# A change to a kernel

A Trainium2 kernel in raw Bass for eight cores. Each change is traced through the code before it is run; then its result is given, and at the end why.

## The inputs

From the reference program:

~~~python
D_MODEL = 1024
BATCH = 1
SEQ = 512
DEPTH = 1
SSD_EXPAND = 2
SSD_D_INNER = SSD_EXPAND * D_MODEL
SSD_HEAD_DIM = 64
SSD_HEADS = SSD_D_INNER // SSD_HEAD_DIM
SSD_GROUPS = 4
SSD_HEADS_PER_GROUP = SSD_HEADS // SSD_GROUPS
SSD_STATE = 128
SSD_CONV = 4
SSD_CHUNK = 128
SSD_BC = SSD_GROUPS * SSD_STATE
SSD_XBC = SSD_D_INNER + 2 * SSD_BC
SSD_IN = SSD_D_INNER + SSD_XBC + SSD_HEADS
SGU_WIDTH = D_MODEL
SGU_GROUPS = 8
SGU_GROUP_DIM = SGU_WIDTH // SGU_GROUPS
SGU_CHUNK = 128
SGU_IN = 2 * SGU_WIDTH
N_BRANCH = 2
GATE_IN = N_BRANCH * D_MODEL
IN_COLS = SSD_IN + SGU_IN + GATE_IN
MIX_WIDTH = SSD_D_INNER + SGU_WIDTH
D_FF = 2816
FFN_CONV = 3
NORM_EPS = 1e-6
LN_EPS = 1e-5
kernel_name = "hybrid_ssd_sgu_convffn_block"
~~~

The reference program's inputs, by name, type and shape, before any split over the cores:

~~~text
x: float32 [1, 512, 1024]
norm1_w: float32 [1, 1024]
w_in: float32 [1, 1024, 9248]
b_gate: float32 [1, 2048]
conv_a_w: float32 [1, 4, 3072]
conv_a_b: float32 [1, 3072]
dt_bias: float32 [1, 32]
a_log: float32 [1, 32]
d_skip: float32 [1, 32]
ssd_norm_w: float32 [1, 2048]
uv_b: float32 [1, 2048]
v_ln_w: float32 [1, 1024]
v_ln_b: float32 [1, 1024]
w_spatial: float32 [1, 8, 128, 128]
b_spatial: float32 [1, 8, 128]
w_branch: float32 [1, 3072, 1024]
w_out: float32 [1, 1024, 1024]
norm2_w: float32 [1, 1024]
w_up: float32 [1, 1024, 5632]
conv_f_w: float32 [1, 3, 5632]
conv_f_b: float32 [1, 5632]
w_down: float32 [1, 2816, 1024]
final_norm_w: float32 [1024]
~~~

## The kernel

This version passes the check below. Parts that the changes do not touch are left out, as marked.

~~~python
from contextlib import ExitStack
import numpy as np
import concourse.bass as bass
from concourse import mybir
F32 = mybir.dt.float32
F32R = mybir.dt.float32r
ALU = mybir.AluOpType
ACT = mybir.ActivationFunctionType
CORES = 8
P = 128
W = 512
D = 1024
S = 512
NT = S // P
KD = D // P
DI = 2048
NH, HD, NG = 32, 64, 4
# ... lines 18 to 20 left out
KF = FF // P
# ... lines 22 to 24 left out
ROWS = OWN + HALO
WIN = S - ROWS
CW = ROWS + 4
# ... lines 28 to 31 left out
BLOCK4 = 4 * ROWS
NORM_EPS, LN_EPS = 1e-6, 1e-5
Z0, X0, B0, C0, DT0 = 0, DI, 2 * DI, 2 * DI + 512, 2 * DI + 1024
# ... lines 35 to 38 left out
C_CFB = C_CFW + 132
C_UB = C_CFB + 44
C_GA, C_GB, C_SKIP = C_UB + 8, C_UB + 16, C_UB + 24
# ... lines 42 to 50 stand in the diff
ORDER += [f"down{FG - 2}", f"down{FG - 1}"]
U = {name: n for n, name in enumerate(ORDER)}
NU = len(ORDER)
SPLIT = ["B0", "B1"] + [f"X{j}{half}" for j in range(NG) for half in range(2)] + ["V00", "V01", "V10", "V11"]
WARM_UP = 9
FIRST, SECOND = slice(0, 2 * W), slice(2 * W, 4 * W)
QUARTERS = [slice(i * W, (i + 1) * W) for i in range(4)]
# ... lines 58 to 70 stand in the diff
        self.eng, self.sem, self.k = eng, sem, 0
    def mark(self, ins):
# ... lines 73 to 79 left out
def build_program(nc):
# ... lines 81 to 94 left out
    with ExitStack() as ctx:
        def sb(name, shape, dt=F32):
            return ctx.enter_context(nc.sbuf_tensor(name, shape, dt))
        def sem(name):
            return ctx.enter_context(nc.semaphore(name))
# ... lines 100 to 106 left out
        ident = sb("ident", [P, P])
        upto = sb("upto", [P, P])
        after = sb("after", [P, P])
# ... lines 110 to 127 left out
        xs = sb("xs", [P, 4, S])
        xw = sb("xw", [P, PT, W])
        bc = sb("bc", [P, PT, NG, ROWS])
        seg = sb("seg", [P, NH * ROWS])
# ... lines 132 to 138 left out
        ys = sb("ys", [P, 3, 4, ROWS])
# ... lines 140 to 142 left out
        ut = sb("ut", [P, KD, ROWS])
        ga = sb("ga", [P, KD, ROWS])
        gb = sb("gb", [P, KD, ROWS])
        pacc = sb("pacc", [P, KD, ROWS])
# ... lines 147 to 164 left out
        mt, ht, n2, xt, sqh, ul, qu = (eight(late_part(KD * ROWS)) for _ in range(7))
        row_diag = late_part(ROWS)[0:ROWS, :]
        y_diag = late_part(ROWS)[0:ROWS, :]
# ... lines 168 to 182 left out
        rows_of = lambda k: nwin[:, k, CW - ROWS:CW]
# ... lines 184 to 187 left out
        narrow = ctx.enter_context(nc.psum_tensor("narrow", [P, 2, W], F32))
        aux = ctx.enter_context(nc.psum_tensor("aux", [P, 2, W], F32))
        ssq_bank = narrow[:, 0, 0:2 * NT + 2].rearrange("p (t i) -> p t i", i=2)
        rb_bank = narrow[:, 1, :]
        bank = lambda job: aux[:, J[job] % 2, :]
        bank4 = lambda job: four(bank(job)[:, 0:BLOCK4])
        nbank = lambda g: narrow[:, NARROW.index(g) % 2, :]
        nbank4 = lambda g: four(nbank(g)[:, 0:BLOCK4])
# ... lines 196 to 199 left out
        quarters_used, units_done = sem("quarters_used"), sem("units_done")
        wide_free = [sem(f"wide_free{i}") for i in range(4)]
        narrow_free = [sem(f"narrow_free{i}") for i in range(2)]
        aux_ready = sem("aux_ready")
# ... lines 204 to 216 left out
        scaled, first_tap, conv_ready, silu_ready = (sem("scaled"), sem("first_tap"), sem("conv_ready"),
                                                     sem("silu_ready"))
        skip_ready = sem("skip_ready")
        cwin_ready, m_ready = sem("cwin_ready"), sem("m_ready")
# ... lines 221 to 227 stand in the diff
        down_done, down_moved = sem("down_done"), sem("down_moved")
        out_sq, out_sum, weighted, stored = sem("out_sq"), sem("out_sum"), sem("weighted"), sem("stored")
        final = [sem(f"final{c}") for c in range(2)]
        dve_steps, pool_steps = sem("dve_steps"), sem("pool_steps")
        def wait_loaded(eng, u, kk=0):
            if u < 2:
                eng.wait_ge(quarter_in[4 * u + kk], 16)
            else:
                eng.wait_ge(loaded[u % LOADS], 16 * (u // LOADS + (1 if u % LOADS > 1 else 0)))
# ... lines 237 to 242 left out
        def wait_bank(eng, job):
            eng.wait_ge(aux_ready, J[job] + 1)
        def wait_end(eng, group):
            eng.wait_ge(units_done, ENDS[group] + 1)
        free_bank = lambda job: aux_free[J[job] % 2]
        free_narrow = lambda g: narrow_free[NARROW.index(g) % 2]
        def wait_freed(eng, job):
            eng.wait_ge(free_bank(job), J[job] // 2 + 1)
        def wait_taken(eng, group):
            eng.wait_ge(free_narrow(group), NARROW.index(group) // 2 + 1)
# ... lines 253 to 257 left out
        def _(sp_eng):
            sp_eng.dma_start(par[:, :], chan).then_inc(par_in, 16)
            for u in range(NU):
# ... lines 261 to 267 left out
                elif u >= HALVED:
                    sp_eng.dma_start(loaded_unit(u)[:, FIRST], units[u, :, FIRST]).then_inc(half_in[u - HALVED], 16)
                    sp_eng.dma_start(loaded_unit(u)[:, SECOND], units[u, :, SECOND]).then_inc(loaded[u % LOADS], 16)
                else:
                    sp_eng.dma_start(loaded_unit(u), units[u]).then_inc(loaded[u % LOADS], 16)
                if u == 0:
                    sp_eng.dma_start(wdt, w_dt).then_inc(wdt_in, 16)
                if u == 1:
                    sp_eng.dma_start(valid[:, :], valid_in).then_inc(small_in, 16)
                    sp_eng.dma_start(flat(heads), heads_in.rearrange("a n -> (a n)")
# ... lines 278 to 284 stand in the diff
                    sp_eng.dma_start(sp2.rearrange("p g t -> p (g t)"), sp_in[1, 0:64]).then_inc(late_in, 16)
                    sp_eng.dma_start(bsp.rearrange("p g t -> p (g t)"),
                                     sb_in.partition_broadcast(P)).then_inc(late_in, 16)
                if u == U["V11"] + LOADS:
                    sp_eng.dma_start(xt.rearrange("p g t -> p (g t)"), x_win).then_inc(xt_in, 16)
                if u == U["pb00"] + LOADS:
                    wait_bank(sp_eng, f"off{NG - 1}")
# ... lines 292 to 347 left out
        def _(act):
            A = nc.scalar.activation
            GELU = ACT.Gelu_apprx_tanh
            nxt = [0]
            def hi_to(last):
                while nxt[0] < min(last, 4 * len(SPLIT)):
                    q = nxt[0]
                    u, kk = U[SPLIT[q // 4]], q % 4
                    if q >= HIGHS:
                        wait_quarter_used(act, q - HIGHS)
                    wait_loaded(act, u, kk)
                    A(high(q), loaded_unit(u)[:, QUARTERS[kk]], ACT.Copy).then_inc(hi_ready, 1)
                    nxt[0] += 1
            col = lambda c: par[:, c:c + 1]
            def first_taps(n, tile):
                if n >= 2:
                    wait_bank(act, f"xt{n - 2}{PT}")
                    act.wait_ge(skip_ready, n - 1)
                elif n == 1:
                    wait_bank(act, f"cb{PT}")
                for f in range(4):
# ... lines 369 to 376 stand in the diff
            A(warm[:, :], minus_half[:, 0:1], ACT.Copy)
            hi_to(1)
            act.wait_ge(par_in, 16)
            for k in range(KD):
                act.wait_ge(x_in[k], 16)
                A(th(k, 0, S), xk(k), ACT.Copy, scale=col(C_N1 + k)).then_inc(t1_hi, 1)
                hi_to(min(k + 2, 6))
                if 0 < k <= POOL_SQUARES:
                    A(sq(k - 1), xk(k - 1), ACT.Square).then_inc(squares, 1)
# ... lines 386 to 393 left out
            def z_rows(j):
                wait_end(act, f"z{j}")
                if j >= 2:
                    act.wait_ge(ys_ready, j - 1)
                    act.wait_ge(y_sq, j - 1)
                A(zs[:, j % 2, :, :], nbank4(f"z{j}"), ACT.Silu).then_inc(free_narrow(f"z{j}"), 1)
            def per_channel(name, c, dst, bias, function):
                g = f"{name}{c}"
                wait_end(act, g)
                for f in range(4):
# ... lines 404 to 438 stand in the diff
                    act.wait_ge(ys_ready, 1)
                elif j > 1:
                    act.wait_ge(sq_added, j - 1)
                A(decay[:, :, :], bank4(f"e{j}"), ACT.Exp).then_inc(free_bank(f"e{j}"), 1)
            def square_y(j):
                act.wait_ge(gated, j + 1)
                A((decay if j else sqacc)[:, :, :], zs[:, j % 2, :, :], ACT.Square).then_inc(y_sq, 1)
# ... lines 446 to 451 stand in the diff
                    per_channel("gb", 0, gb, C_GB, ACT.Sigmoid)
                    per_channel("gb", 1, gb, C_GB, ACT.Sigmoid)
# ... lines 454 to 469 stand in the diff
                cut = slice(c * W, (c + 1) * W)
                act.wait_ge(units_done, U[f"V{c}1"] + 1)
                if c == 0:
                    act.wait_ge(m_ready, NG)
                A(vb[:, cut], wide[64:P, 2 * c + 1, :], ACT.Copy).then_inc(vb_low, 1)
                for i, v in enumerate((va, vb)):
                    act.wait_ge(v_sum, 2 * c + i + 1)
                    A(v[:, cut], v[:, cut], GELU).then_inc(wide_free[2 * c + i], 1)
# ... lines 478 to 485 stand in the diff
            square_h(0)
            square_h(1)
            wait_bank(act, "hrow")
            A(row_scale, bank("hrow")[:, 0:ROWS], ACT.Copy).then_inc(rows_ready, 1)
            for i in range(FG):
                act.wait_ge(f_conv, i + 1)
                A(cv[:, i % 2, 0:2, :], cv[:, i % 2, 0:2, :], ACT.Silu).then_inc(f_silu, 1)
            for c in range(2):
                act.wait_ge(down_done, c + 1)
                A(down_low[:, c * W:(c + 1) * W], wide[OWN:2 * OWN, c, :], ACT.Copy).then_inc(down_moved, 1)
# ... lines 496 to 504 left out
        def _(dve):
# ... lines 506 to 508 left out
            def lo_to(last):
                while nxt[0] < min(last, 4 * len(SPLIT)):
                    q = nxt[0]
                    u, part = U[SPLIT[q // 4]], QUARTERS[q % 4]
                    dve.wait_ge(hi_ready, q + 1)
                    V.tensor_tensor(low_unit(u)[:, part], loaded_unit(u)[:, part], high(q).bitcast(F32),
                                    ALU.subtract).then_inc(lo_ready, 1)
                    nxt[0] += 1
# ... lines 517 to 549 left out
            for k in range(KD):
                V.scalar_tensor_tensor(nwin[:, k, :], xk(k)[:, S - CW:S], col(C_N1 + k), rb[:, S - CW:S], ALU.mult,
                                       ALU.mult).then_inc(rows_normed, 1)
            lo_to(11)
            def norm_rows(n, u):
# ... lines 555 to 563 stand in the diff
                                dve.wait_ge(first_tap, 4 * n + f + 1)
                            else:
                                st.wait(last[f])
                            ins = V.scalar_tensor_tensor(xs[:, f, back:S], wide[:, f, 0:S - back],
                                                         col(C_CAW + 24 * (3 - back) + tile + f), xs[:, f, back:S],
                                                         ALU.mult, ALU.add)
                            if back < 3:
                                last[f] = st.mark(ins)
                            else:
                                ins.then_inc(conv_ready, 1)
# ... lines 574 to 582 left out
            for i in range(1, 4):
                ins = V.tensor_tensor(dpre, parts[:, :, i, :], dpre, ALU.add)
                if i < 3:
                    st.link(ins)
                else:
                    ins.then_inc(free_bank("dtt"), 1)
            wait_freed(dve, "dtt")
            V.scalar_tensor_tensor(du, dpre, -1.0, dpre, ALU.mult, ALU.min).then_inc(dt_pre, 1)
            lo_to(13)
            wait_end(dve, "C")
            cps = nbank("C")[:, 0:4 * CW].rearrange("p (f n) -> p f n", f=4)
            last = [None] * 4
            def c_tap(tap):
                for f in range(4):
# ... lines 597 to 600 left out
                    else:
                        st.wait(last[f])
# ... lines 603 to 605 left out
                    else:
                        ins.then_inc(free_narrow("C"), 1)
            c_tap(3)
            c_tap(2)
            dve.wait_ge(dt_exp, 1)
            V.tensor_scalar(du, dex, 1.0, None, ALU.add).then_inc(dt_one, 1)
            c_tap(1)
            c_tap(0)
            dve.wait_ge(dt_one, 1)
            st.link(V.scalar_tensor_tensor(dex, du, 1.0, dex, ALU.subtract, ALU.subtract))
            st.link(V.reciprocal(adt[:, :, :], du))
            st.link(V.tensor_tensor(adt[:, :, :], adt[:, :, :], dex, ALU.mult))
            lo_to(14)
            dve.wait_ge(dt_ln, 1)
            st.link(V.tensor_tensor(dln, dln, adt[:, :, :], ALU.subtract))
            st.link(V.scalar_tensor_tensor(dt[:, :, :], dpre, 0.0, dln, ALU.max, ALU.add))
            st.link(V.tensor_tensor(dt[:, :, :], dt[:, :, :],
                                    valid[:, 0:NT].unsqueeze(2).to_broadcast([P, NT, NH]), ALU.mult))
# ... lines 624 to 636 stand in the diff
                dve.wait_ge(silu_ready, 4 * j + 8)
                if j:
                    dve.wait_ge(ys_ready, j)
                V.tensor_tensor(skipped[:, :, :], xs[:, :, WIN:S], cols(C_SKIP + 4 * j), ALU.mult).then_inc(skip_ready, 1)
            def turned_x(j, t):
                wait_bank(dve, f"xt{j}{t}")
                if t == 0 and j:
                    wait_bank(dve, f"off{j - 1}")
                if t == PT and j:
                    wait_bank(dve, f"yd{j - 1}")
                if t == 0 and j == 0:
                    dve.wait_ge(wgt_ready, 1)
                w = (wgt[:, t, j * HG:(j + 1) * HG] if t < PT else dt[:, PT, j * HG:(j + 1) * HG])
                V.tensor_tensor(by_head(xw[:, t, :] if t < PT else xwin[:, :]), by_head(bank(f"xt{j}{t}")),
                                per_head(w, P), ALU.mult).then_inc(free_bank(f"xt{j}{t}"), 1)
            def scan(j):
# ... lines 653 to 657 left out
                V.tensor_tensor(decay[:, :, :], bank4(f"off{j}"), decay[:, :, :],
                                ALU.mult).then_inc(free_bank(f"off{j}"), 1)
                st.wait(k1)
                wait_freed(dve, f"off{j}")
                V.tensor_tensor(tmp[:, :, :], tmp[:, :, :], decay[:, :, :], ALU.add).then_inc(free_bank(f"yd{j}"), 1)
                wait_freed(dve, f"yd{j}")
                wait_taken(dve, f"z{j}")
# ... lines 665 to 671 stand in the diff
                dve.wait_ge(y_sq, j + 1)
                if j > 1:
# ... lines 674 to 705 stand in the diff
                if c == 0:
                    dve.wait_ge(m_ready, NG)
                    dve.wait_ge(bias_in_place, 16)
                V.scalar_tensor_tensor(va[:, cut], wide[:, 2 * c, :], rst[:, PT:PT + 1], v_bias[:, cut], ALU.mult,
                                       ALU.add).then_inc(v_sum, 1)
                dve.wait_ge(vb_low, c + 1)
                st.link(V.tensor_tensor(vb[:, cut], wide[0:64, 2 * c + 1, :], vb[:, cut], ALU.add))
                V.scalar_tensor_tensor(vb[:, cut], vb[:, cut], rst[0:64, NT:NT + 1], v_bias[0:64, cut], ALU.mult,
                                       ALU.add).then_inc(v_sum, 1)
            two_tiles = ((va, P), (vb, 64))
            def v_stats(c):
                for i, (v, n) in enumerate(two_tiles):
# ... lines 718 to 731 stand in the diff
            st.wait(v_stats(1))
            for i, (v, n) in enumerate(two_tiles):
# ... lines 734 to 747 stand in the diff
                st.link(V.tensor_tensor(half(qu, c), half(qu, c), half(bsp, c), ALU.add))
                k = st.mark(V.tensor_tensor(half(qu, c), half(qu, c), half(ut, c), ALU.mult))
            st.wait(k)
            def gated_mix(c):
                wait_bank(dve, f"mix{c}")
# ... lines 753 to 782 stand in the diff
                wait_end(dve, f"wo{c}")
                V.tensor_tensor(half(ht, c), nbank4(f"wo{c}"), half(xt, c), ALU.add).then_inc(h_done, 1)
                dve.wait_ge(h_done, c + 1)
                V.tensor_tensor(half(n2, c), half(ht, c), cols(C_N2 + 4 * c), ALU.mult).then_inc(free_narrow(f"wo{c}"), 1)
            wait_bank(dve, "hsq")
            V.tensor_scalar(msy[0:ROWS, 3:4], bank("hsq")[0:ROWS, 0:1], 1.0 / D, NORM_EPS, ALU.mult,
                            ALU.add).then_inc(free_bank("hsq"), 1)
            dve.wait_ge(rst_ready, 4)
            st.link(V.tensor_tensor(rsy[0:ROWS, 5:6], rsy[0:ROWS, 3:4], valid[0:ROWS, NT:NT + 1], ALU.mult))
            V.tensor_scalar(row_diag, ident[0:ROWS, 0:ROWS], rsy[0:ROWS, 5:6], None, ALU.mult).then_inc(r2_ready, 1)
            dve.wait_ge(rows_ready, 1)
            def conv_up(i):
# ... lines 795 to 797 left out
                per_channel = lambda c: (par[:, c:c + 2 * KF].rearrange("p (a k) -> p a k", a=2)[:, :, 2 * i:2 * i + 2]
                                         .unsqueeze(3).to_broadcast([P, 2, 2, OWN]))
                wait_end(dve, f"up{i}")
                rows = scaled_rows[:, i % 2, :, :]
# ... lines 802 to 835 left out
        def _(pe):
            MM = nc.tensor.matmul
            turn = nc.tensor.transpose
            n_job = [0]
            def job(name):
                n = n_job[0]
                assert JOBS[n] == name, (JOBS[n], name)
                if n >= 2:
                    pe.wait_ge(aux_free[n % 2], n // 2)
# ... lines 845 to 853 stand in the diff
                    if group == 0:
                        pe.wait_ge(t1_lo, k + 1)
                    for f in range(4):
                        if half == 0 and kk == 0 and group:
# ... lines 858 to 860 left out
                        first, last = half == 0 and kk == 0, half == 1 and kk == 3
# ... lines 862 to 864 left out
                    if kk == 3:
                        ins.then_inc(units_done, 1)
                    else:
                        ins.then_inc(quarters_used, 1)
                    between(kk)
            def open_narrow(name):
# ... lines 871 to 895 stand in the diff
            b_dt = job("dt")
            def beside_b(half):
                def between(kk):
                    k = 4 * half + kk
                    if kk == 3:
                        pe.wait_ge(wdt_ready, 1)
                        for i in range(4):
                            ins = MM(b_dt[32 * i:32 * i + 32, :], wdt[:, 4 * half + i, :], xk(4 * half + i), start=half == 0,
                                     stop=half == 1)
                        if half:
                            ins.then_inc(aux_ready, 1)
                    if k == 5:
                        pe.wait_ge(dve_steps, KD - 1)
                        for t in range(NT + 1):
                            at_t = t * P if t < NT else VB
                            ins = MM(ssq_bank[:, t, :], sq(0)[:, at_t:at_t + P], ones[:, 0:2], start=True, stop=True)
                        ins.then_inc(ssq_ready, 1)
                    if k == 6:
                        pe.wait_ge(diag_ready, NT)
                        MM(rb_bank, ones[:, :], diag[:, :], start=True, stop=True).then_inc(rb_ready, 1)
# ... lines 916 to 927 left out
            ins.then_inc(aux_ready, 1)
            def b_rows(t):
                if t == 0:
                    pe.wait_ge(silu_ready, 4)
                    pe.wait_ge(cwin_ready, 1)
                b = job(f"cb{t}")
                for g in range(NG):
# ... lines 935 to 942 stand in the diff
                cut = b[:, t * NH:(t + 1) * NH]
                ins = MM(cut, after[:, :], adt[:, t, :], start=True, stop=t == PT - 1)
                for t2 in range(t + 1, PT):
                    ins = MM(cut, ones[:, :], adt[:, t2, :], start=False, stop=t2 == PT - 1)
            ins.then_inc(aux_ready, 1)
            def segments(c):
                b = job(f"seg{c}")
                pe.wait_ge(vseg_ready, c + 1)
                MM(b[:, 0:BLOCK4], after[:, :], vseg(c).rearrange("p a r -> p (a r)"), start=True,
                   stop=True).then_inc(aux_ready, 1)
            def decay_rows(j):
                b = job(f"e{j}")
                for h in range(HG):
                    t, f = h % 2, h // 2
                    n = j * HG + h
# ... lines 958 to 972 stand in the diff
                if j == 0:
# ... lines 974 to 980 left out
                ins.then_inc(aux_ready, 1)
                b = job(f"yd{j}")
                wait_freed(pe, f"xt{j}{PT}")
                pe.wait_ge(m_ready, j + 1)
                for h in range(HG):
                    i, f = h % 2, h // 2
# ... lines 987 to 1031 stand in the diff
                        pe.wait_ge(both_ready, 2)
                    wl = low_unit(u)[:, QUARTERS[kk]]
                    opens, closes = half == 0 and kk == 0, half == 1 and kk == 3
                    MM(first, th(k, VA, VA + P), high(q), start=opens, stop=False)
# ... lines 1036 to 1040 left out
                    if opens:
                        ins = MM(second[0:64, :], th(k, VB, VA), wl, start=False, stop=False)
                    if kk == 3:
                        ins.then_inc(units_done, 1)
# ... lines 1045 to 1066 stand in the diff
                for i, (v, s) in enumerate(((va, sp), (vb, sp2))):
                    for g in range(4):
                        for t in range(2):
                            at_d = (4 * c + g) * P + t * 64
# ... lines 1071 to 1079 stand in the diff
                    ins = MM(b[0:ROWS, 0:2], src[:, k, :], ones[:, 0:2], start=k == 0, stop=k == n - 1)
                ins.then_inc(aux_ready, 1)
            def row(name, src):
                b = job(name)
# ... lines 1084 to 1096 stand in the diff
                pe.wait_ge(m_done, q + 1)
                for c in range(2):
                    window(f"wo{c}", U[f"wo{c}{q}"], q == 0, q == 1, lambda kk: mt[:, 4 * q + kk, :])
# ... lines 1100 to 1110 left out
            def down_unit(d):
                u = U[f"down{d}"]
                last = d == KF // 2 - 1
# ... lines 1114 to 1168 left out
def kernel(x, norm1_w, w_in, b_gate, conv_a_w, conv_a_b, dt_bias, a_log, d_skip, ssd_norm_w, uv_b, v_ln_w, v_ln_b,
# ... lines 1170 to 1174 left out
    tiles = lambda a: np.asarray(a).reshape(-1, P).T
# ... lines 1176 to 1217 left out
~~~

## The check

Each version is built for the chip and then run in the instruction-level simulator with its race detector on. The run must end, and the outputs must be finite and agree with the reference within bounds. A version can fail by a data race, a semaphore race, a deadlock, NaN or inf, wrong values, a read of memory that it has not written, or a refusal by the build. The simulator fills memory that was never written with NaN and refuses most reads of bytes that still belong to an earlier tile.

## Change 1, to the kernel above

~~~diff
--- before.py
+++ after.py
@@ -42,9 +42,9 @@
 C_LNW, C_LNB = C_SKIP + 16, C_SKIP + 24
 NPAR = C_LNB + 8
 FG = KF // 2
-ORDER = ["B0", "B1", "C0", "C1", "z00", "z01", "X00", "X01", "u00", "u01", "u10", "u11", "z10", "z11", "X10", "X11",
-         "gb00", "gb01", "gb10", "gb11", "z20", "z21", "X20", "X21", "ga00", "ga01", "ga10", "ga11", "z30", "z31",
-         "pa00", "pa10", "X30", "X31", "pa01", "pa11", "V00", "V01", "V10", "V11", "pa02", "pa12", "pa03", "pa13",
+ORDER = ["B0", "B1", "C0", "C1", "z00", "z01", "u00", "X00", "u01", "X01", "u10", "u11", "z10", "X10", "z11", "X11",
+         "gb00", "gb01", "gb10", "gb11", "z20", "X20", "z21", "X21", "ga00", "ga01", "ga10", "ga11", "z30", "X30", "z31",
+         "X31", "pa00", "pa10", "pa01", "pa11", "V00", "V01", "pa02", "V10", "pa12", "V11", "pa03", "pa13",
          "pb00", "pb01", "pb10", "pb11", "wo00", "wo10", "wo01", "wo11", "up0:0", "up1:0", "up0:1", "up1:1"]
 for _i in range(2, FG):
     ORDER += [f"up{_i}:0", f"up{_i}:1", f"down{_i - 2}"]
@@ -58,13 +58,13 @@
 HALVED = NU - 2
 POOL_SQUARES = 6
 LOADS, HIGHS = 12, 4
-NARROW = ["C", "z0", "u0", "u1", "z1", "gb0", "gb1", "z2", "ga0", "ga1", "z3", "pa00", "pa10", "pa01", "pa11",
-          "pa02", "pa12", "pa03", "pa13", "pb0", "pb1", "wo0", "wo1"] + [f"up{i}" for i in range(FG)]
-ENDS = {g: U[g] if g.startswith("pa") else U[f"{g}:1"] if g.startswith("up") else U[f"{g}1"] for g in NARROW}
+NARROW = ["C", "z0", "u0", "u1", "z1", "gb0", "gb1", "z2", "ga0", "ga1", "z3", "pa0", "pa1",
+          "pb0", "pb1", "wo0", "wo1"] + [f"up{i}" for i in range(FG)]
+ENDS = {g: U[f"{g}3"] if g.startswith("pa") else U[f"{g}:1"] if g.startswith("up") else U[f"{g}1"] for g in NARROW}
 JOBS = ["dt", "dtt"] + [f"cb{t}" for t in range(NT)] + ["sums"] + [f"seg{c}" for c in range(8)]
 for _j in range(NG):
     JOBS += [f"e{_j}"] + [f"xt{_j}{t}" for t in range(NT)] + [f"off{_j}", f"yd{_j}"]
-JOBS += ["r0", "r1", "mix0", "mix1", "ysq", "yrow", "hsq", "hrow"]
+JOBS += ["r0", "r1", "ysq", "mix0", "yrow", "mix1", "hsq", "hrow"]
 J = {name: n for n, name in enumerate(JOBS)}
 class Steps:
     def __init__(self, eng, sem):
@@ -221,7 +221,7 @@
         gated, ys_ready, y_sq, sq_added = sem("gated"), sem("ys_ready"), sem("y_sq"), sem("sq_added")
         sp_ready, v_ready, yb_ready, bias_in_place = sem("sp_ready"), sem("v_ready"), sem("yb_ready"), sem("bias_in_place")
         both_ready, vb_low, v_sum = sem("both_ready"), sem("vb_low"), sem("v_sum")
-        y_diag_ready, gates_scaled = sem("y_diag_ready"), sem("gates_scaled")
+        y_diag_ready = sem("y_diag_ready")
         m_done, h_done, n2_ready, h_sq = sem("m_done"), sem("h_done"), sem("n2_ready"), sem("h_sq")
         r2_ready, rows_ready = sem("r2_ready"), sem("rows_ready")
         f_conv, f_silu, f_prod = sem("f_conv"), sem("f_silu"), sem("f_prod")
@@ -278,7 +278,7 @@
                                      .partition_broadcast(P)).then_inc(small_in, 16)
                 if u == U["B1"] + LOADS:
                     sp_eng.dma_start(v_bias[:, :], bias_in.partition_broadcast(P)).then_inc(bias_in_place, 16)
-                if u == U["V10"] + LOADS:
+                if u == U["V01"] + LOADS:
                     wait_bank(sp_eng, f"xt{NG - 1}{PT}")
                     sp_eng.wait_ge(skip_ready, NG)
                     sp_eng.dma_start(sp.rearrange("p g t -> p (g t)"), sp_in[0]).then_inc(late_in, 16)
@@ -369,8 +369,8 @@
                     act.wait_ge(scaled, 4 * n + f + 1)
                     A(xs[:, f, :], wide[:, f, :], ACT.Identity, bias=col(C_CAB + tile + f),
                       scale=col(C_CAW + 72 + tile + f)).then_inc(first_tap, 1)
-            def silus(n):
-                for f in range(4):
+            def silus(n, tiles=range(4)):
+                for f in tiles:
                     act.wait_ge(conv_ready, 4 * n + f + 1)
                     A(xs[:, f, :], xs[:, f, :], ACT.Silu).then_inc(silu_ready, 1)
             act.wait_ge(consts, 6)
@@ -404,35 +404,31 @@
                     ins = A(dst[:, 4 * c + f, :], nbank4(g)[:, f, :], function, bias=col(bias + 4 * c + f))
                 ins.then_inc(free_narrow(g), 1)
             z_rows(0)
-            hi_to(13)
             act.wait_ge(dt_pre, 1)
             A(dex, du, ACT.Exp).then_inc(dt_exp, 1)
-            hi_to(14)
+            hi_to(13)
             act.wait_ge(dt_one, 1)
             A(dln, du, ACT.Ln).then_inc(dt_ln, 1)
-            hi_to(16)
+            hi_to(14)
             wait_taken(act, "C")
             A(cwin[:, :, :], cwin[:, :, :], ACT.Silu).then_inc(cwin_ready, 1)
             for t in range(PT):
+                hi_to(15 + t)
                 wait_bank(act, f"cb{t}")
                 A(bc[:, t, :, :], bank4(f"cb{t}"), ACT.Copy).then_inc(free_bank(f"cb{t}"), 1)
-                hi_to(17 + t)
+            hi_to(19)
+            per_channel("u", 0, ut, C_UB, GELU)
             hi_to(20)
             first_taps(1, 0)
             wait_bank(act, "sums")
             A(er[:, :, :], bank("sums")[:, 0:PT * NH].rearrange("p (t h) -> p t h", t=PT),
               ACT.Exp).then_inc(free_bank("sums"), 1)
-            def decays(first):
-                for c in range(first, first + 4):
-                    wait_bank(act, f"seg{c}")
-                    A(seg[:, c * BLOCK4:(c + 1) * BLOCK4], bank(f"seg{c}")[:, 0:BLOCK4],
-                      ACT.Exp).then_inc(free_bank(f"seg{c}"), 1)
-            decays(0)
-            per_channel("u", 0, ut, C_UB, GELU)
-            decays(4)
+            for c in range(8):
+                wait_bank(act, f"seg{c}")
+                A(seg[:, c * BLOCK4:(c + 1) * BLOCK4], bank(f"seg{c}")[:, 0:BLOCK4],
+                  ACT.Exp).then_inc(free_bank(f"seg{c}"), 1)
             per_channel("u", 1, ut, C_UB, GELU)
             silus(1)
-            z_rows(1)
             def decay_rows(j):
                 wait_bank(act, f"e{j}")
                 if j == 1:
@@ -446,6 +442,8 @@
             for j in range(1, NG):
                 hi_to(8 * j + 13)
                 decay_rows(j - 1)
+                hi_to(8 * j + 19)
+                z_rows(j)
                 hi_to(8 * j + 20)
                 first_taps(j + 1, 4 * j)
                 if j == 1:
@@ -454,16 +452,19 @@
                 elif j == 2:
                     per_channel("ga", 0, ga, C_GA, ACT.Sigmoid)
                     per_channel("ga", 1, ga, C_GA, ACT.Sigmoid)
-                silus(j + 1)
+                if j < NG - 1:
+                    silus(j + 1)
+                else:
+                    silus(NG, (0, 1))
+                    hi_to(8 * NG + 14)
+                    silus(NG, (2, 3))
+                    hi_to(8 * NG + 16)
                 square_y(j - 1)
                 if j == 2:
                     act.wait_ge(t1_lo, KD)
                     for i in range(2):
                         A(vboth[:, :, 64 * i:64 * i + 64], t1[:, i, :].rearrange("p (k s) -> p k s", k=KD)[:, :, VB:VA],
                           ACT.Copy).then_inc(both_ready, 1)
-                if j < NG - 1:
-                    z_rows(j + 1)
-            hi_to(8 * NG + 13)
             decay_rows(NG - 1)
             hi_to(8 * NG + 20)
             def v_rows(c):
@@ -478,8 +479,8 @@
                     if c == 0 and i == 1:
                         hi_to(8 * NG + 24)
             v_rows(0)
+            square_y(NG - 1)
             v_rows(1)
-            square_y(NG - 1)
             def square_h(c):
                 act.wait_ge(h_done, c + 1)
                 A(sqh[:, 4 * c:4 * c + 4, :], ht[:, 4 * c:4 * c + 4, :], ACT.Square).then_inc(h_sq, 1)
@@ -555,9 +556,11 @@
                 dve.wait_ge(units_done, u + 1)
                 for f in range(4):
                     V.tensor_tensor(wide[:, f, :], wide[:, f, :], rb[:, :], ALU.mult).then_inc(scaled, 1)
-            def taps(n, tile):
+            def taps(n, tile, beside=0):
                 last = [None] * 4
                 for pair in ((0, 1), (2, 3)):
+                    if pair == (2, 3):
+                        lo_to(beside)
                     for back in (1, 2, 3):
                         for f in pair:
                             if back == 1:
@@ -624,13 +627,13 @@
             dve.wait_ge(a_exp, 1)
             V.scalar_tensor_tensor(adt[:, :, :], dt[:, :, :], -1.0, all_tiles(heads[:, 1, :]), ALU.mult,
                                    ALU.mult).then_inc(adt_ready, 1)
-            lo_to(19)
+            lo_to(18)
             wait_bank(dve, f"cb{PT}")
             V.tensor_tensor(cbm[:, :, :], bank4(f"cb{PT}"), over_heads(upto[:, WIN_AT:P]),
                             ALU.mult).then_inc(free_bank(f"cb{PT}"), 1)
-            lo_to(20)
+            lo_to(19)
             norm_rows(1, U["X01"])
-            taps(1, 0)
+            taps(1, 0, 20)
             wait_freed(dve, "sums")
             V.tensor_tensor(wgt[:, :, :], er[:, :, :], dt[:, 0:PT, :], ALU.mult).then_inc(wgt_ready, 1)
             def skip(j):
@@ -665,7 +668,7 @@
                 V.tensor_tensor(zs[:, j % 2, :, :], tmp[:, :, :], zs[:, j % 2, :, :], ALU.mult).then_inc(gated, 1)
                 dve.wait_ge(gated, j + 1)
                 if j == 3:
-                    wait_end(dve, "pa10")
+                    dve.wait_ge(units_done, U["pa10"] + 1)
                 V.tensor_tensor(ys[:, j % 3, :, :], zs[:, j % 2, :, :], cols(C_SN + 4 * j),
                                 ALU.mult).then_inc(ys_ready, 1)
             def add_y_square(j):
@@ -674,32 +677,27 @@
                     dve.wait_ge(sq_added, j - 1)
                 V.tensor_tensor(sqacc[:, :, :], sqacc[:, :, :], decay[:, :, :], ALU.add).then_inc(sq_added, 1)
             half = lambda t, c: t[:, 4 * c:4 * c + 4, :]
-            def branch_a(c, q):
-                g = f"pa{c}{q}"
-                wait_end(dve, g)
-                if q == 0:
-                    V.tensor_copy(half(pacc, c), nbank4(g)).then_inc(free_narrow(g), 1)
-                else:
-                    wait_taken(dve, f"pa{c}{q - 1}")
-                    V.tensor_tensor(half(pacc, c), nbank4(g), half(pacc, c), ALU.add).then_inc(free_narrow(g), 1)
-            lo_to(21)
             skip(0)
-            lo_to(24)
             for j in range(1, NG):
-                for t in range(NT):
-                    turned_x(j - 1, t)
-                    lo_to(8 * j + 17 + t)
+                lo_to(8 * j + 14)
+                turned_x(j - 1, 0)
+                lo_to(8 * j + 15)
+                turned_x(j - 1, 1)
+                lo_to(8 * j + 16)
+                turned_x(j - 1, 2)
+                lo_to(8 * j + 17)
+                turned_x(j - 1, 3)
+                lo_to(8 * j + 19)
                 norm_rows(j + 1, U[f"X{j}1"])
-                taps(j + 1, 4 * j)
+                taps(j + 1, 4 * j, 8 * j + 20)
+                if j == NG - 1:
+                    lo_to(8 * NG + 14)
                 scan(j - 1)
+                if j == NG - 1:
+                    lo_to(8 * NG + 16)
                 skip(j)
                 if j > 1:
                     add_y_square(j - 1)
-                lo_to(8 * j + 21)
-                if j > 1:
-                    for c in range(2):
-                        branch_a(c, j - 2)
-                lo_to(8 * j + 24)
             def v_rows(c):
                 cut = slice(c * W, (c + 1) * W)
                 dve.wait_ge(units_done, U[f"V{c}1"] + 1)
@@ -718,14 +716,15 @@
                     dve.wait_ge(wide_free[2 * c + i], 1)
                     k = st.mark(V.bn_stats(bns[0:n, i, c, :], v[0:n, c * W:(c + 1) * W]))
                 return k
-            lo_to(8 * NG + 20)
-            v_rows(0)
-            lo_to(8 * NG + 21)
             for t in range(NT):
                 turned_x(NG - 1, t)
-                lo_to(8 * NG + 22 + t)
+                lo_to(8 * NG + 17 + t)
+            v_rows(0)
+            lo_to(8 * NG + 23)
+            scan(NG - 1)
+            lo_to(8 * NG + 24)
             v_stats(0)
-            scan(NG - 1)
+            add_y_square(NG - 1)
             v_rows(1)
             for c in range(2):
                 k = st.mark(V.tensor_tensor(half(ul, c), half(ut, c), cols(C_LNW + 4 * c), ALU.mult))
@@ -734,14 +733,12 @@
                 st.link(V.bn_aggr(bna[0:n, i, :], bns[0:n, i, :, :].rearrange("p a b -> p (a b)")))
             st.link(V.tensor_scalar(msy[:, 1:2], bna[:, 0, 1:2], 1.0, LN_EPS, ALU.mult, ALU.add))
             V.tensor_scalar(msy[0:64, 2:3], bna[0:64, 1, 1:2], 1.0, LN_EPS, ALU.mult, ALU.add).then_inc(msq_ready, 1)
-            add_y_square(NG - 1)
             dve.wait_ge(rst_ready, 2)
             for i, (v, n) in enumerate(two_tiles):
                 V.tensor_scalar(v[0:n, :], v[0:n, :], bna[0:n, i, 0:1], rsy[0:n, 1 + i:2 + i], ALU.subtract,
                                 ALU.mult).then_inc(v_ready, 1)
             dve.wait_ge(late_in, 48)
             for c in range(2):
-                branch_a(c, 2)
                 wait_bank(dve, f"r{c}")
                 V.tensor_tensor(half(qu, c), bank4(f"r{c}"), cols(C_LNB + 4 * c), ALU.mult).then_inc(free_bank(f"r{c}"), 1)
                 wait_freed(dve, f"r{c}")
@@ -753,30 +750,29 @@
                 V.tensor_tensor(mixed, bank4(f"mix{c}"), half(ul, c), ALU.mult).then_inc(free_bank(f"mix{c}"), 1)
                 wait_freed(dve, f"mix{c}")
                 V.tensor_tensor(half(qu, c), half(qu, c), mixed, ALU.add).then_inc(yb_ready, 1)
-            branch_a(0, 3)
-            gated_mix(0)
-            dve.wait_ge(yb_ready, 1)
-            gated_mix(1)
-            branch_a(1, 3)
+            for c in range(2):
+                wait_end(dve, f"pa{c}")
+                wait_taken(dve, f"ga{c}")
+                V.tensor_tensor(half(pacc, c), nbank4(f"pa{c}"), half(ga, c), ALU.mult).then_inc(free_narrow(f"pa{c}"), 1)
             wait_bank(dve, "ysq")
             V.tensor_scalar(msy[0:ROWS, 0:1], bank("ysq")[0:ROWS, 0:1], 1.0 / DI, NORM_EPS, ALU.mult,
                             ALU.add).then_inc(free_bank("ysq"), 1)
+            gated_mix(0)
             dve.wait_ge(rst_ready, 3)
             V.tensor_scalar(y_diag, ident[0:ROWS, 0:ROWS], rsy[0:ROWS, 0:1], None, ALU.mult).then_inc(y_diag_ready, 1)
+            dve.wait_ge(yb_ready, 1)
+            gated_mix(1)
             wait_bank(dve, "yrow")
-            wait_taken(dve, "ga1")
-            V.tensor_tensor(ga[:, :, :], ga[:, :, :], bank("yrow")[:, 0:ROWS].unsqueeze(1).to_broadcast([P, KD, ROWS]),
+            for c in range(2):
+                wait_taken(dve, f"pa{c}")
+            V.tensor_tensor(pacc[:, :, :], pacc[:, :, :], bank("yrow")[:, 0:ROWS].unsqueeze(1).to_broadcast([P, KD, ROWS]),
                             ALU.mult).then_inc(free_bank("yrow"), 1)
-            wait_freed(dve, "yrow")
-            wait_taken(dve, "pa13")
-            wait_taken(dve, "pa03")
-            V.tensor_tensor(pacc[:, :, :], pacc[:, :, :], ga[:, :, :], ALU.mult).then_inc(gates_scaled, 1)
             for c in range(2):
                 wait_end(dve, f"pb{c}")
                 wait_taken(dve, f"gb{c}")
                 V.tensor_tensor(half(gb, c), nbank4(f"pb{c}"), half(gb, c), ALU.mult).then_inc(free_narrow(f"pb{c}"), 1)
                 wait_taken(dve, f"pb{c}")
-                dve.wait_ge(gates_scaled, 1)
+                wait_freed(dve, "yrow")
                 V.tensor_tensor(half(mt, c), half(gb, c), half(pacc, c), ALU.add).then_inc(m_done, 1)
             dve.wait_ge(xt_in, 16)
             for c in range(2):
@@ -845,9 +841,10 @@
                 n_job[0] += 1
                 return aux[:, n % 2, :]
             weights = lambda u, kk, w0, w1: loaded_unit(u)[:, kk * W + w0:kk * W + w1]
-            def by_channels(n, between=lambda kk: None):
+            def by_channels(n, between=lambda kk: None, before=lambda kk: None):
                 u, half, group = U[SPLIT[n]], n % 2, n // 2
                 for kk in range(4):
+                    before(kk)
                     k = 4 * half + kk
                     q = 4 * n + kk
                     pe.wait_ge(lo_ready, q + 1)
@@ -871,25 +868,36 @@
                 n = NARROW.index(name)
                 if n >= 2:
                     pe.wait_ge(narrow_free[n % 2], n // 2)
+            def window_part(name, u, kk, first, last, rows, n=ROWS):
+                if kk == 0:
+                    if first:
+                        open_narrow(name)
+                    wait_loaded(pe, u)
+                o = nbank(name)
+                for f in range(4):
+                    for t in range(2):
+                        ins = MM(o[t * 64:(t + 1) * 64, f * n:(f + 1) * n],
+                                 weights(u, kk, f * P + t * 64, f * P + (t + 1) * 64), rows(kk),
+                                 start=first and kk == 0 and f == 0, stop=last and kk == 3 and f == 3)
+                if kk == 3:
+                    ins.then_inc(units_done, 1)
             def window(name, u, first, last, rows, n=ROWS, between=lambda kk: None):
-                if first:
-                    open_narrow(name)
-                o = nbank(name)
-                wait_loaded(pe, u)
                 for kk in range(4):
-                    for f in range(4):
-                        for t in range(2):
-                            ins = MM(o[t * 64:(t + 1) * 64, f * n:(f + 1) * n],
-                                     weights(u, kk, f * P + t * 64, f * P + (t + 1) * 64), rows(kk),
-                                     start=first and kk == 0 and f == 0, stop=last and kk == 3 and f == 3)
-                    if kk == 3:
-                        ins.then_inc(units_done, 1)
+                    window_part(name, u, kk, first, last, rows, n)
                     between(kk)
             def project(name, half, between=lambda kk: None):
                 window(name, U[f"{name}{half}"], half == 0, half == 1, lambda kk: rows_of(4 * half + kk), ROWS, between)
+            def beside(name, half):
+                return lambda kk: window_part(name, U[f"{name}{half}"], kk, half == 0, half == 1,
+                                              lambda kk: rows_of(4 * half + kk))
             def branch_a(c, q):
                 pe.wait_ge(ys_ready, q + 1)
-                window(f"pa{c}{q}", U[f"pa{c}{q}"], True, True, lambda kk: ys[:, q % 3, kk, :])
+                window(f"pa{c}", U[f"pa{c}{q}"], q == 0, q == 3, lambda kk: ys[:, q % 3, kk, :])
+            def branch_a_beside(c, q):
+                def part(kk):
+                    pe.wait_ge(ys_ready, q + 1)
+                    window_part(f"pa{c}", U[f"pa{c}{q}"], kk, q == 0, q == 3, lambda kk: ys[:, q % 3, kk, :])
+                return part
             pe.wait_ge(consts, 9)
             for _ in range(WARM_UP):
                 MM(wide[:, 0, 0:P], ones[:, :], ident[:, :], start=True, stop=True)
@@ -935,8 +943,8 @@
                     ins = MM(b[:, g * ROWS:(g + 1) * ROWS], xs[:, g, t * P:(t + 1) * P], cwin[:, g, :], start=g == 0,
                              stop=g == NG - 1)
                 ins.then_inc(aux_ready, 1)
-            by_channels(2)
-            by_channels(3, b_rows)
+            by_channels(2, lambda kk: b_rows(kk - 2) if kk > 1 else None, beside("u0", 0))
+            by_channels(3, lambda kk: b_rows(kk + 2) if kk < 2 else None, beside("u0", 1))
             b = job("sums")
             pe.wait_ge(adt_ready, 1)
             for t in range(PT):
@@ -958,15 +966,13 @@
                     ins = MM(b[t * 64:(t + 1) * 64, f * ROWS:(f + 1) * ROWS],
                              adt[:, PT, n:n + 1].to_broadcast([P, 64]), upto[:, WIN_AT:P], start=f == 0, stop=f == 3)
                 ins.then_inc(aux_ready, 1)
-            def places(j):
-                def between(t):
-                    if t == 0:
-                        pe.wait_ge(silu_ready, 4 * (j + 2))
-                    b = job(f"xt{j}{t}")
-                    for f in range(4):
-                        ins = turn(b[:, f * P:(f + 1) * P], xs[:, f, t * P:(t + 1) * P], ident[:, :])
-                    ins.then_inc(aux_ready, 1)
-                return between
+            def place_rows(j, t):
+                if t == 0:
+                    pe.wait_ge(silu_ready, 4 * (j + 2))
+                b = job(f"xt{j}{t}")
+                for f in range(4):
+                    ins = turn(b[:, f * P:(f + 1) * P], xs[:, f, t * P:(t + 1) * P], ident[:, :])
+                ins.then_inc(aux_ready, 1)
             def scan(j):
                 b = job(f"off{j}")
                 wait_freed(pe, f"xt{j}2")
@@ -987,45 +993,46 @@
                     ins = MM(b[i * 64:(i + 1) * 64, f * ROWS:(f + 1) * ROWS], xwin[:, h * HD:(h + 1) * HD], mm[:, h, :],
                              start=f == 0, stop=f == 3)
                 ins.then_inc(aux_ready, 1)
-            project("u0", 0)
-            project("u0", 1, segments)
-            project("u1", 0, lambda kk: segments(4 + kk))
-            project("u1", 1)
-            project("z1", 0)
-            project("z1", 1)
-            at_second = lambda f, j: lambda kk: f(j) if kk == 1 else None
-            by_channels(4, at_second(decay_rows, 0))
-            by_channels(5, places(0))
-            project("gb0", 0)
-            scan(0)
-            project("gb0", 1)
-            project("gb1", 0)
-            project("gb1", 1)
-            project("z2", 0)
-            project("z2", 1)
-            by_channels(6, at_second(decay_rows, 1))
-            by_channels(7, places(1))
-            project("ga0", 0)
-            scan(1)
-            project("ga0", 1)
-            project("ga1", 0)
-            project("ga1", 1)
-            project("z3", 0)
-            project("z3", 1)
+            project("u1", 0, segments)
+            project("u1", 1, lambda kk: segments(4 + kk))
+            def first_half(j):
+                def between(kk):
+                    if kk == 1:
+                        decay_rows(j)
+                    elif kk > 1:
+                        place_rows(j, kk - 2)
+                return between
+            def second_half(j):
+                def between(kk):
+                    if kk < 2:
+                        place_rows(j, kk + 2)
+                    elif kk == 3:
+                        scan(j)
+                return between
+            by_channels(4, first_half(0), beside("z1", 0))
+            by_channels(5, second_half(0), beside("z1", 1))
+            for c in range(2):
+                project(f"gb{c}", 0)
+                project(f"gb{c}", 1)
+            by_channels(6, first_half(1), beside("z2", 0))
+            by_channels(7, second_half(1), beside("z2", 1))
+            for c in range(2):
+                project(f"ga{c}", 0)
+                project(f"ga{c}", 1)
+            by_channels(8, first_half(2), beside("z3", 0))
+            by_channels(9, second_half(2), beside("z3", 1))
             branch_a(0, 0)
             branch_a(1, 0)
-            by_channels(8, at_second(decay_rows, 2))
-            by_channels(9, places(2))
             branch_a(0, 1)
-            scan(2)
             branch_a(1, 1)
-            def v_unit(c, half, between=lambda kk: None):
+            def v_unit(c, half, between=lambda kk: None, before=lambda kk: None):
                 u, n = U[f"V{c}{half}"], 10 + 2 * c + half
                 first, second = wide[:, 2 * c, :], wide[:, 2 * c + 1, :]
                 if half == 0:
                     for i in range(2):
                         pe.wait_ge(conv_ready, 4 * NG + 2 * c + i + 1)
                 for kk in range(4):
+                    before(kk)
                     k, q = 4 * half + kk, 4 * n + kk
                     pe.wait_ge(lo_ready, q + 1)
                     if (c, k) == (0, 0):
@@ -1045,22 +1052,20 @@
                     else:
                         ins.then_inc(quarters_used, 1)
                     between(kk)
-            v_unit(0, 0, at_second(decay_rows, 3))
-            v_unit(0, 1)
-            v_unit(1, 0, places(NG - 1))
-            scan(NG - 1)
+            v_unit(0, 0, lambda kk: decay_rows(NG - 1) if kk == 1 else None)
+            v_unit(0, 1, lambda kk: place_rows(NG - 1, kk))
+            v_unit(1, 0, lambda kk: scan(NG - 1) if kk == 2 else None, branch_a_beside(0, 2))
             def spatial_rows(c):
                 b = job(f"r{c}")
                 pe.wait_ge(sp_ready, 1)
                 side = lambda t: t[:, 4 * c:4 * c + 4, :].rearrange("p g t -> p (g t)")
                 MM(b[:, 0:BLOCK4], ones[:, :], side(sp), start=True, stop=False)
                 MM(b[:, 0:BLOCK4], ones[0:64, :], side(sp2), start=False, stop=True).then_inc(aux_ready, 1)
-            v_unit(1, 1)
-            branch_a(0, 2)
+            v_unit(1, 1, before=branch_a_beside(1, 2))
+            branch_a(0, 3)
             spatial_rows(0)
-            branch_a(1, 2)
             spatial_rows(1)
-            branch_a(0, 3)
+            branch_a(1, 3)
             def mix(c):
                 b = job(f"mix{c}")
                 pe.wait_ge(v_ready, 2)
@@ -1071,9 +1076,6 @@
                             ins = MM(b[t * 64:(t + 1) * 64, g * ROWS:(g + 1) * ROWS], v[:, at_d:at_d + 64],
                                      s[:, 4 * c + g, :], start=g == 0 and i == 0, stop=g == 3 and i == 1)
                 ins.then_inc(aux_ready, 1)
-            mix(0)
-            mix(1)
-            branch_a(1, 3)
             def square_sums(name, src, n):
                 b = job(name)
                 for k in range(n):
@@ -1084,13 +1086,15 @@
                 MM(b[:, 0:ROWS], ones[0:ROWS, :], src, start=True, stop=True).then_inc(aux_ready, 1)
             pe.wait_ge(sq_added, NG - 1)
             square_sums("ysq", sqacc, 4)
+            mix(0)
+            pe.wait_ge(y_diag_ready, 1)
+            row("yrow", y_diag)
+            mix(1)
             def branch_b(c, q):
                 pe.wait_ge(yb_ready, q + 1)
                 window(f"pb{c}", U[f"pb{c}{q}"], q == 0, q == 1, lambda kk: qu[:, 4 * q + kk, :])
             branch_b(0, 0)
             branch_b(0, 1)
-            pe.wait_ge(y_diag_ready, 1)
-            row("yrow", y_diag)
             branch_b(1, 0)
             branch_b(1, 1)
             for q in range(2):
~~~

### Trace

1. The diff, hunk by hunk.
 - ORDER: u units now sit beside X0, z units beside X1 to X3, and pa02/pa12 beside V10/V11.
 - NARROW and ENDS: eight pa groups become pa0 and pa1. JOBS: the tail becomes r0, r1, ysq, mix0, yrow, mix1.
 - `gates_scaled` is removed. The sp/sp2/bsp load moves to `U["V01"] + LOADS`.
 - ACT: `silus` takes tiles, the `hi_to` points move, `z_rows` moves before `first_taps`, `square_y(NG-1)` moves between the v_rows, and the seg exps form one loop.
 - DVE: `taps` takes `beside`, the `lo_to` points move, the pa copies and adds go, `scan(NG-1)` follows v_rows(0), and pacc comes straight from PSUM times ga.
 - PE: `window_part`, `beside` and `before` interleave narrow matmuls with the wide quarters; scans and transposes sit inside quarters.

2. Does the PE order match ORDER, as `units_done` needs? By_channels(2) runs u00 part kk, then X00 part kk. At kk = 3 the increments are u00 (6), then X00 (7). By_channels(3) gives u01 (8), X01 (9), and u10, u11 are 10, 11. Then z10, X10, z11, X11 are 12 to 15, and gb is 16 to 19. In the middle z20, X20, z21, X21 are 20 to 23. At the end V00 and V01 are 36 and 37, then pa02 38, V10 39, pa12 40, V11 41, pa03 42, pa13 43. All agree.

3. Narrow bank counts: C 0, z0 1, u0 2, u1 3, z1 4, gb0 5, gb1 6, z2 7, ga0 8, ga1 9, z3 10, pa0 11, pa1 12, pb0 13. Opening pa0 waits `narrow_free[1] >= 5`, met by z0, u1, gb0, z2, ga1. Opening pa1 waits `narrow_free[0] >= 6`, met by C, u0, z1, gb1, ga0, z3. The long pa0 and pa1 groups hold different banks, so neither `start` clears the other's written bits; the Trainium skill's PSUM page gives the clear as one bank over the written quadrants. This holds.

4. Aux jobs: e0 is 15, xt00 16, off0 20, yd0 21; e3 is 36, yd3 42, r0 43, r1 44, ysq 45, mix0 46, yrow 47, mix1 48. The PE calls follow that order: spatial_rows(0), spatial_rows(1), ysq, mix0, yrow, mix1. Before yrow the PE waits on `y_diag_ready`, which DVE gives after gated_mix(0), and mix0 is issued before that wait. No cycle is visible here.

5. Is the new pa arithmetic ordered? `wait_end(pa{c})` covers all four q, and `wait_taken(ga{c})` covers the gates. The yrow multiply waits on both pa products, and the final add waits on yrow's free. Product order aside, the formula is unchanged. The rewrite of ys slot 0 at j = 3 waits for `U["pa10"] + 1` = 34, so both of its readers are done.

6. Now the first trips of the interleave. SPLIT quarters are B0 0 to 3, B1 4 to 7, X00 8 to 11, X01 12 to 15. HIGHS = 4, so ACT must wait for use of quarter q-4 before writing high q: `if q >= HIGHS: wait_quarter_used(act, q - HIGHS)`. The helper's body is left out, but its argument is printed. For q = 12 it is quarter 8, X00 at kk = 0.

7. What stands before quarter 8 on the PE? `by_channels(2, ..., beside("u0", 0))` calls `before(kk)` first in each trip. At kk = 0 this is `window_part("u0", U["u00"], 0, True, False, ...)`, which runs `open_narrow("u0")`. With n = 2 the wait is `pe.wait_ge(narrow_free[0], 1)`. The X00 matmuls come after it in the PE's program, and a waiting instruction is not passed by later matmuls: the TensorE page lets only LDWEIGHTS be pulled ahead and keeps matmuls in order.

8. Who raises `narrow_free[0]` to 1? Even entries of NARROW use it, and the first is C. Its release is `ins.then_inc(free_narrow("C"), 1)` inside `c_tap`. Some lines of c_tap are left out, yet every call of it stands after `lo_to(13)` and `wait_end(dve, "C")`. An earlier increment by another user would also make `wait_taken(act, "C")`, a wait for 1, meaningless. The release is therefore behind `lo_to(13)` on DVE.

9. What does `lo_to(13)` need? It runs q up to 12, and for q = 12 it waits `hi_ready >= 13`. That increment comes from ACT's copy for q = 12. ACT reaches it in `hi_to(13)`, now after `dt_pre` and the dex Exp. `dt_pre` is given by DVE before `lo_to(13)`, so that part is met. The copy then waits for quarter 8.

10. Could an earlier `hi_to` in the lines left out have done q = 12? Any such call would pass through the same wait on quarter 8, so its place does not matter. Could DVE skip it? The hunks around `taps` and around the later `lo_to(19)` leave `lo_to(13)` where it is, and the earlier call is `lo_to(12)`, which stops at q = 11.

11. Closing the chain: PE quarter 8 waits for C's bank release; DVE's release waits for low 12; low 12 waits for high 12; high 12 waits for PE quarter 8. In the old order PE ran X00 straight after z0 with no narrow group to open, so quarter 8 completed and the chain was open. C and u0 share narrow bank 0, and u0 now opens ahead of X00. No timing alters the four waits.

12. Remaining places, briefly. The later `beside` groups open z1 (index 4, needs u0's release), z2 (needs gb0's) and z3 (needs gb1's). ACT gives all of these before the matching X quarters. The SP wait on xt33 at unit 49 is behind V01 on the PE, with loads to 49 already issued. Neither adds a cycle.

13. Forecast: the fault met first is certain on every schedule, a wait cycle over PE, DVE and ACT at X00's first quarter. The engines should stop there for ever, with no output written.

Verdict before the run: it deadlocks (chance of passing: 4 in 100).

### Result

The version deadlocked.

~~~text
DeadlockException: Deadlock detected!
simulate(): machine quiescent with 25 timeline(s) still parked — deadlock:
  core 0 I-1822: parked on SemWait { wait: SyncWait { sync_type: semaphore, id: 130, ant_name: Some("narrow_free0"), wait_mode: sem_ge_imm, wait_value: Some(1), wait_reg: None }, receive_overhead_ns: 12 }
  core 0 I-265: parked on SemWait { wait: SyncWait { sync_type: semaphore, id: 167, ant_name: Some("adt_ready"), wait_mode: sem_ge_imm, wait_value: Some(1), wait_reg: None }, receive_overhead_ns: 35 }
  core 0 I-413: parked on SemWait { wait: SyncWait { sync_type: semaphore, id: 124, ant_name: Some("quarters_used"), wait_mode: sem_ge_imm, wait_value: Some(7), wait_reg: None }, receive_overhead_ns: 4 }
  core 0 I-883: parked on SemWait { wait: SyncWait { sync_type: semaphore, id: 122, ant_name: Some("hi_ready"), wait_mode: sem_ge_imm, wait_value: Some(13), wait_reg: None }, receive_overhead_ns: 7 }
[cut]
~~~

## Trying a fix

Steps 6 to 11 found this fault. The message shows the PE's `narrow_free0` >= 1 from `open_narrow("u0")`, DVE's `hi_ready` >= 13 from `lo_to(13)`, and `quarters_used` >= 7, ACT's wait for quarter 8 (3 + 3 + 1). `adt_ready` follows from DVE's stop; the list is cut.

~~~diff
--- before.py
+++ after.py
@@ -592,5 +592,5 @@
             wait_freed(dve, "dtt")
             V.scalar_tensor_tensor(du, dpre, -1.0, dpre, ALU.mult, ALU.min).then_inc(dt_pre, 1)
-            lo_to(13)
+            lo_to(12)
             wait_end(dve, "C")
             cps = nbank("C")[:, 0:4 * CW].rearrange("p (f n) -> p f n", f=4)
~~~

Low 11 needs high 11, which needs only quarter 7, used before X00. DVE then releases C, the PE passes quarter 8, and `lo_to(14)` makes lows 12 and 13 before quarters 12 and 13. ACT gives `dt_exp` before `hi_to(13)`, so the last taps of C are not held. Recounting the later points up to `lo_to(8 * NG + 24)` and the banks to yrow shows no further cycle. The remaining risk is a buffer shared through lines left out, which the deadlock would have hidden. Chance of passing: 80 in 100.

The patched version passed the check.

The run confirms that ending the low quarters at 11 before C's taps opens the circle, and that no later fault stops this check; the patched version was not run on a chip. The patch cures the fault by removing one link, the DVE program order that put low 12 ahead of C's release, and keeps the whole interleave of the change. It gives up only low quarter 12 ahead of C's taps. The later `lo_to(14)` makes it.

## Why change 1 failed

The rule comes from the code plus the Trainium skill's TensorE page: matmuls start in program order, so X00's quarters cannot pass a wait that stands before them. The passing kernel also had `lo_to(13)` before the taps of C. It was protected because by_channels(2) opened no narrow group before its first quarter. A chip would hang on the same semaphore waits.

The trace in hindsight. The forecast was right, and by the true cause. Steps 6 to 9 decided it.

Step 12 is false at "z3 (needs gb1's)". z3 has index 10 and waits for `narrow_free[0]` at 5, met by C, u0, z1, gb1 and ga0, so the last release needed is ga0's.

Step 11 is loose at "the four waits". Three links are semaphore waits; the link from C's release back to low 12 is DVE program order.

Steps 6 and 8 leaned on the body of `wait_quarter_used` and on lines of `c_tap` that are left out. The waits parked in the message agree with both readings, and the passing run of the patched version bears out the circle.

To carry over. When a matmul group that must open a shared PSUM bank is moved ahead of work on the same PE queue, follow that bank's release back through the releasing engine's program order, and check that nothing before it needs, directly or through another engine, the work now queued behind the wait.
